# A change to a kernel

A Trainium2 kernel in Tile for eight cores. Each change is traced through the code before it is run; then its result is given, and at the end why.

## The inputs

From the reference program:

~~~python
D_MODEL = 1024
BATCH = 1
SEQ = 512
DEPTH = 2
N_HEADS_A = 8
D_COMP_A = 32
D_V_A = 2 * D_COMP_A
WIDTH_A = N_HEADS_A * D_V_A
ROPE_DIMS = D_COMP_A // 4
ROPE_THETA = 500000.0
Q_BLOCK = 128
WIDTH_B = 512
CONV_WIDTH = 31
N_GROUPS_C = 4
GROUP_C = 128
WIDTH_C = N_GROUPS_C * GROUP_C
N_BRANCH = 3
IN_WIDTH = 3 * WIDTH_A + 2 * WIDTH_B + WIDTH_C
D_FF = -(-8 * D_MODEL // (3 * 256)) * 256
EPS = 1e-6
kernel_name = 'hybrid_diffattn_conformer_fnet_gated'
_drawn_inputs = setup_float32
def setup_float32(seed: int = 0) -> dict:
    key = jax.random.key(0)
    ks = jax.random.split(key, 24)
    f32 = jnp.float32
    L, D = DEPTH, D_MODEL
    def nrm(k, shape, scale):
        return jax.random.normal(k, shape, f32) * scale
    return {
        'x': nrm(ks[0], (BATCH, SEQ, D), 1.0),
        'norm1_g': 1.0 + nrm(ks[1], (L, D), 0.02),
        'w_in': nrm(ks[2], (L, D, IN_WIDTH), D ** -0.5),
        'qnorm_g': 1.0 + nrm(ks[3], (L, D_COMP_A), 0.02),
        'knorm_g': 1.0 + nrm(ks[4], (L, D_COMP_A), 0.02),
        'lambda_q1': nrm(ks[5], (L, D_COMP_A), 0.1),
        'lambda_k1': nrm(ks[6], (L, D_COMP_A), 0.1),
        'lambda_q2': nrm(ks[7], (L, D_COMP_A), 0.1),
        'lambda_k2': nrm(ks[8], (L, D_COMP_A), 0.1),
        'subln_g': 1.0 + nrm(ks[9], (L, D_V_A), 0.02),
        'w_proj_a': nrm(ks[10], (L, WIDTH_A, D), WIDTH_A ** -0.5),
        'conv_w': nrm(ks[11], (L, CONV_WIDTH, WIDTH_B), CONV_WIDTH ** -0.5),
        'conv_b': nrm(ks[12], (L, WIDTH_B), 0.02),
        'conv_ln_g': 1.0 + nrm(ks[13], (L, WIDTH_B), 0.02),
        'conv_ln_b': nrm(ks[14], (L, WIDTH_B), 0.02),
        'w_proj_b': nrm(ks[15], (L, WIDTH_B, D), WIDTH_B ** -0.5),
        'w_proj_c': nrm(ks[16], (L, WIDTH_C, D), WIDTH_C ** -0.5),
        'w_gate': nrm(ks[17], (L, D, N_BRANCH * D), D ** -0.5),
        'b_gate': nrm(ks[18], (L, N_BRANCH * D), 0.02),
        'w_out': nrm(ks[19], (L, D, D), D ** -0.5),
        'norm2_g': 1.0 + nrm(ks[20], (L, D), 0.02),
        'w_ffn_in': nrm(ks[21], (L, D, 2 * D_FF), D ** -0.5),
        'w_ffn_out': nrm(ks[22], (L, D_FF, D), D_FF ** -0.5),
    }
def setup_float32(seed=0):
    import zlib
    import numpy as np
    out = dict(_drawn_inputs(seed))
    spreads = {}
    factors = {'qnorm_g': 4.694,
     'knorm_g': 6.361,
     'lambda_k2': 3.086,
     'subln_g': 4.676,
     'conv_b': 3.154,
     'conv_ln_g': 5.307,
     'conv_ln_b': 5.81,
     'b_gate': 8.0,
     'norm2_g': 3.223}
    for name, (base, spread) in spreads.items():
        noise = np.random.default_rng([zlib.crc32(name.encode()), seed]).standard_normal(out[name].shape)
        drawn = base * np.exp(spread * noise) if base else spread * noise
        out[name] = __import__('jax').numpy.asarray(drawn.astype(out[name].dtype))
    for name, factor in factors.items():
        out[name] = (out[name] * factor).astype(out[name].dtype)
    return out
def setup_inputs():
    return {k: jnp.asarray(v).astype(jnp.bfloat16) for k, v in setup_float32(0).items()}
~~~

## The kernel

This version passes the check below. Parts that the changes do not touch are left out, as marked.

~~~python
import math
import numpy as np
import ml_dtypes
import concourse.bass as bass
from concourse import mybir
AF = mybir.ActivationFunctionType
ALU = mybir.AluOpType
AX = mybir.AxisListType
BF = mybir.dt.bfloat16
F32 = mybir.dt.float32
I32 = mybir.dt.int32
EPS = 1e-6
E = mybir.EngineType
S = 512
NC_ = 2
T = S // NC_
NB = T // 128
DFF = 2816
FC = DFF // 8
NEWTON = 2
def input_shard_spec():
    return {}
def _consts():
# ... lines 24 to 38 left out
    C = (np.cos(an) * nrm).reshape(4, 128, 2, 256)
# ... lines 40 to 43 left out
def kernel(tc, ins, outs):
# ... lines 45 to 52 left out
    V, A, PE, GP = nc.vector, nc.scalar, nc.tensor, nc.gpsimd
    with tc.sbuf_pool(name="w", bufs=1) as wp, tc.sbuf_pool(name="wk", bufs=2) as wk, tc.sbuf_pool(name="w1", bufs=1) as w1, \
# ... lines 55 to 57 left out
        def mm_t(shape, dt=F32):
            return pmm.tile(shape, dt, name="mm", tag="mm")
        def at_t(shape, dt=F32):
            return pat.tile(shape, dt, name="at", tag="at")
        def sm_t(shape, dt=F32):
            return psm_.tile(shape, dt, name="sm", tag="sm")
        rb = {}
        for l in range(2):
            for c in range(NC_):
                for n in ("ab", "mg", "x2", "a2"):
                    rb[n, l, c] = rb[n, 0, c] if l else wp.tile([128, 8, T], BF, name=f"r_{n}{c}")
                rb["s2", l, c] = wp.tile([128, 8, NB], F32, name=f"r_s2{l}{c}")
            rb["fr", l] = rb["fr", 0] if l else wp.tile([128, 8, 256], BF, name="r_fr")
            rb["cs", l] = wp.tile([128, 8, 8], F32, name=f"r_cs{l}")
        for c in range(NC_):
            rb["x3", c] = wp.tile([128, 8, T], BF, name=f"r_x3{c}")
            rb["s3", c] = wp.tile([128, 8, NB], F32, name=f"r_s3{c}")
        NSEM = 2 * (5 * NC_ + 2 + NC_) + 3 * NC_ + 8
        with tc.collective(replica_groups=G8, shared_outs=[t[:] for t in {id(t): t for t in rb.values()}.values()], sems=NSEM) as cc:
            sem_it = iter(cc.sems)
            def xchg(dst, src, **kw):
                sm = next(sem_it)
                inc = cc.remote_dma_broadcast_einops(dst, src, remote_sem=sm, **kw)
                cc.wait_inc(sm, inc, acquire=[dst])
            x = ins["x"]
            xts = [wk.tile([128, NB, 1024], BF, name=f"xt{i}", tag="ao") for i in range(2)]
# ... lines 84 to 86 left out
            def ld(**kw):
                hold(nc.sync.dma_start(**kw))
            gd = GP.dma_start
            W = [{}, {}]
            held = []
            def hold(dma):
                for after in held:
                    tc.add_manual_dep(dma.ins, after.ins.name, mybir.DependencyInfo(mybir.DependencyClass.Sync, mybir.DependencyReason.DATA), reason="load order")
            def load_win(l):
                w = W[l]["win"] = wp.tile([128, 8, 448], BF, name=f"win{l}", tag="win")
                wv = ins["w_in"][l].rearrange("(k p) f -> p k f", p=128)
                for i in range(5):
                    ld(out=w[:, :, 64 * i:64 * i + 64], in_=wv[:, :, bass.ds(pid * 64 + 512 * i, 64)])
                    if i == 1 and l == 0:
                        ld(out=xts[1][:], in_=xv[:, NB:2 * NB, :])
                        ld(out=rowq[:, 0:64], in_=ins["qnorm_g"].rearrange("l e -> (l e)").unsqueeze(0))
                        ld(out=rowq[:, 64:128], in_=ins["knorm_g"].rearrange("l e -> (l e)").unsqueeze(0))
                ld(out=w[:, :, 320:448], in_=wv[:, :, bass.ds((pid // 2) * 128 + 2560, 128)])
            def load_wg(l):
                w = W[l]["wg"] = wp.tile([128, 8, 384], BF, name=f"wg{l}", tag="wg")
                wv = ins["w_gate"][l].rearrange("(k p) f -> p k f", p=128)
                for b in range(3):
                    ld(out=w[:, :, 128 * b:128 * b + 128], in_=wv[:, :, bass.ds(pid * 128 + 1024 * b, 128)])
            def load_proj(l):
                w = W[l]
                w["wab"] = wp.tile([128, 8, 128], BF, name=f"wab{l}", tag="wab")
                w["wc"] = wp.tile([128, 4, 128], BF, name=f"wc{l}", tag="wc")
                ld(out=w["wab"][0:64], in_=ins["w_proj_a"][l].rearrange("(k p) f -> p k f", p=64)[:, :, own])
                ld(out=w["wab"][64:128], in_=ins["w_proj_b"][l].rearrange("(k p) f -> p k f", p=64)[:, :, own])
                ld(out=w["wc"][:], in_=ins["w_proj_c"][l].rearrange("(k p) f -> p k f", p=128)[:, :, own])
            def load_wo(l):
                w = W[l]["wo"] = wp.tile([128, 8, 128], BF, name=f"wo{l}", tag="wo")
                ld(out=w[:], in_=ins["w_out"][l].rearrange("(k p) f -> p k f", p=128)[:, :, own])
            def load_wfi(l):
                w = W[l]["wfi"] = wp.tile([128, 8, 704], BF, name=f"wfi{l}", tag="wfi")
                wv = ins["w_ffn_in"][l].rearrange("(k p) f -> p k f", p=128)
                ld(out=w[:, :, 0:FC], in_=wv[:, :, bass.ds(pid * FC, FC)])
                ld(out=w[:, :, FC:2 * FC], in_=wv[:, :, bass.ds(pid * FC + DFF, FC)])
            def load_wfo(l):
                w = W[l]["wfo"] = wp.tile([128, 3, 1024], BF, name=f"wfo{l}", tag="wfo")
                wv = ins["w_ffn_out"][l]
                ld(out=w[:, 0:2, :], in_=wv[bass.ds(pid * FC, 256), :].rearrange("(i p) f -> p i f", p=128))
                ld(out=w[0:96, 2, :], in_=wv[bass.ds(pid * FC + 256, 96), :])
            sm = wp.tile([32, 128], BF, name="smalls")
            V.memset(sm[:], 0.0)
            smg = wp.tile([8, 128], BF, name="smg")
            rowq = wp.tile([1, 128], BF, name="rowq")
            row = wk.tile([1, 384], BF, name="row", tag="l2")
            cbt = wp.tile([128, 578], BF, name="cbt")
# ... lines 136 to 143 left out
            cosd_t = wp.tile([128, 64], F32, name="cosd_t")
            ld(out=cosd_t[:], in_=cfd[:, :])
            cosd = cosd_t[:].rearrange("p (b t e) -> p b t e", b=4, t=2)
            kT = wp.tile([128, 2, 512], BF, name="kT")
            qT = wp.tile([128, 2, 512], BF, name="qT")
            GP.memset(kT[96:97, :, :], 1.0)
            vt = wp.tile([128, 4, 72], BF, name="vt")
            GP.memset(vt[:, :, 64:65], 1.0)
            gpad = wp.tile([128, 544], BF, name="gpad")
            GP.memset(gpad[:], 0.0)
            mxt = [wp.tile([128, 2 * NB, 32], BF, name=f"mxt{i}") for i in range(2)]
            for i in range(2):
                GP.memset(mxt[i][:], 0.0)
            cwt = wp.tile([62, 64], BF, name="cwt")
# ... lines 158 to 167 left out
            tab = wp.tile([128, 4, 512], BF, name="tab")
            xo_tok = wk.tile([128, 4, 128], BF, name="xo_tok", tag="l2")
# ... lines 170 to 174 left out
            def run(g, n=10 ** 6):
                for _ in range(n):
                    if next(g, None) is None:
                        break
            def later(n, g):
                for _ in range(n):
                    yield 1
                yield from g
            def steps(g, n):
                for _ in range(n):
                    if next(g, None) is None:
                        return
                    yield 1
            def chain(*fs):
                for f in fs:
                    yield from (f() if callable(f) else f)
            def par(*gens):
                gens = list(gens)
                while gens:
                    gens = [g for g in gens if next(g, None) is not None]
            def rsqrt(v, y, n):
                u = wk.tile([128, n], F32, name=f"rs_u{n}")
                V.tensor_scalar(y.bitcast(I32), v.bitcast(I32), -0.5, float(0x5F3759DF), op0=ALU.mult, op1=ALU.add)
                yield 1
                for _ in range(NEWTON):
                    V.scalar_tensor_tensor(u[:], y, -0.5, y, op0=ALU.mult, op1=ALU.mult)
                    yield 1
                    V.tensor_tensor(u[:], u[:], v, op=ALU.mult)
                    yield 1
                    V.scalar_tensor_tensor(y, u[:], 1.5, y, op0=ALU.add, op1=ALU.mult)
                    yield 1
            def hilo(h, cols, n, scale):
                V.tensor_scalar(h[:, 0, :], cols, scale, None, op0=ALU.mult)
                yield 1
                V.scalar_tensor_tensor(h[:, 1, :], cols, scale, h[:, 0, :], op0=ALU.mult, op1=ALU.subtract)
                yield 1
            def hl_t(n):
                return wk.tile([128, 2, n], BF, name=f"hl{n}", tag=f"hl{n}")
            def spread(ps, h, b, P):
                for i in range(2):
                    PE.matmul(ps, h[:, i, b:b + 1].to_broadcast([128, P]), ident, start=(i == 0), stop=(i == 1))
            def bcast(h, n, dst):
                ps = sm_t([128, n * 128])
                for b in range(n):
                    spread(ps[:, b * 128:(b + 1) * 128], h, b, 128)
                A.activation(dst, ps[:], AF.Copy)
            warm = wk.tile([128, 1], F32, name="warm")
            V.memset(warm[:], 0.0)
            A.activation(warm[:], warm[:], AF.Exp)
            wz = wp.tile([128, 512], BF, name="wz")
            V.memset(wz[:], 0.0)
            def busy(ps, n):
                N = ps.shape[-1]
                for _ in range(n):
                    PE.matmul(ps, wz[:, 0:128], wz[:, 0:N], start=True, stop=True)
# ... lines 230 to 233 left out
            g1 = wp.tile([128, 8], F32, name="g1")
            V.tensor_copy(g1[:], psg[:])
            vxp = wp.tile([128, 4], F32, name="vxp")
            vx = wp.tile([128, 4], F32, name="vx0")
            rs0 = wp.tile([128, 4], F32, name="rs0")
            rbc0 = wp.tile([128, 512], F32, name="rbc0")
            wq_hi = w1.tile([128, 8, 128], BF, name="wq_hi")
            wq_lo = w1.tile([128, 8, 128], BF, name="wq_lo")
            w0 = W[0]["win"]
            def x_in(c):
                for h in range(2):
                    ps = at_t([128, 4, T], BF)
                    for k in range(4):
                        for b in range(NB):
                            PE.transpose(ps[:, k, b * 128:(b + 1) * 128], xts[c][:, b, (4 * h + k) * 128:(4 * h + k + 1) * 128], ident)
                    V.tensor_copy(rb["x3", c][:, 4 * h:4 * h + 4, :], ps[:])
            def x_g(c, ks):
                for k in ks:
                    if c:
                        GP.tensor_scalar(rb["x2", 0, c][:, k, :], rb["x3", c][:, k, :], g1[:, k:k + 1], None, op0=ALU.mult)
                    else:
                        A.activation(rb["x2", 0, c][:, k, :], rb["x3", c][:, k, :], AF.Copy, scale=g1[:, k:k + 1])
            def x_stat(c):
                for b in range(NB):
                    junk = wk.tile([128, 1024], BF, name="junk", tag="l1")
                    A.activation(junk[:], xts[c][:, b, :], AF.Square, accum_out=vxp[:, c * NB + b:c * NB + b + 1])
            def x_vx(c):
                V.tensor_scalar(vx[:, c * NB:(c + 1) * NB], vxp[:, c * NB:(c + 1) * NB], 1.0 / 1024, EPS, op0=ALU.mult, op1=ALU.add)
            def w_hilo(k):
                A.activation(wq_hi[:, k, :], w0[:, k, 0:128], AF.Copy, scale=g1[:, k:k + 1])
                V.scalar_tensor_tensor(wq_lo[:, k, :], w0[:, k, 0:128], g1[:, k:k + 1], wq_hi[:, k, :], op0=ALU.mult, op1=ALU.subtract)
            gqk = wp.tile([128, 2, 4, 32], F32, name="gqk")
            def gqk_in():
                prow = sm_t([128, 128])
                PE.matmul(prow[:], ones[0:1, :], rowq[:], start=True, stop=True)
                for l in range(2):
                    V.tensor_copy(gqk[:, l].rearrange("p (a b) e -> p a b e", a=2),
                                  prow[:].rearrange("p (a l e) -> p l a e", a=2, l=2)[:, l].unsqueeze(2).to_broadcast([128, 2, 2, 32]))
            smT = wp.tile([128, 32], F32, name="smT")
            smh = wp.tile([128, 32], F32, name="smh")
            nlam = wp.tile([128, 2], F32, name="nlam")
            sgt = wp.tile([128, 2, 64], F32, name="sgt")
            dgw = []
            def small_params():
                psm = sm_t([128, 32], BF)
                PE.transpose(psm[:], sm[:], ident[0:32, 0:32])
                V.tensor_copy(smT[:], psm[:])
                V.tensor_scalar(smh[:], psm[:], 0.5, None, op0=ALU.mult)
                V.tensor_copy(smT[0:64, 17:23], smT[64:128, 17:23])
                V.tensor_copy(smh[0:64, 17:23], smh[64:128, 17:23])
            taps = wp.tile([128, 2, 16], BF, name="taps")
            GP.memset(taps[64:128, :, 15:16], 0.0)
            def tap_params():
                pt = sm_t([128, 2, 31])
                for h in range(2):
                    PE.matmul(pt[64 * h:64 * h + 64].rearrange("p l t -> p (l t)"), cwt[:], ident[0:62, 0:62], start=True, stop=True)
                V.tensor_scalar(taps[0:64], pt[0:64, :, 0:31:2], 0.5, None, op0=ALU.mult)
                V.tensor_scalar(taps[64:128, :, 0:15], pt[64:128, :, 1:31:2], 0.5, None, op0=ALU.mult)
            def tap_diag(l):
                d = wp.tile([128, 16, 64], BF, name=f"dgw{l}")
                GP.tensor_tensor(d[:], eye2.unsqueeze(1).to_broadcast([128, 16, 64]),
                                 taps[:, l, :].unsqueeze(2).to_broadcast([128, 16, 64]), op=ALU.mult)
                dgw.append(d)
            def lam_params():
                prow = mm_t([128, 384])
                PE.matmul(prow[:], ones[0:1, :], row[:], start=True, stop=True)
                rowb = wk.tile([128, 384], F32, name="rowb", tag="l1")
                A.activation(rowb[:], prow[:], AF.Copy)
                yield 1
                lamp = wk.tile([128, 2, 64], F32, name="lamp")
                rl = rowb[:, 128:384].rearrange("p (i t e) -> p i t e", i=2, t=2)
                V.tensor_tensor(lamp[:], rl[:, :, 0], rl[:, :, 1], op=ALU.mult)
                lams = wk.tile([128, 4], F32, name="lams")
                V.tensor_reduce(lams[:], lamp[:].rearrange("p i (l e) -> p (i l) e", l=2), axis=AX.X, op=ALU.add)
                yield 1
                lame = wk.tile([128, 4], F32, name="lame")
# ... lines 310 to 315 left out
            xo = [wk.tile([128, T], F32, name=f"xo0_{c}", tag=f"xr{c}") for c in range(NC_)]
            def x_own():
                ps = sm_t([128, 512], BF)
                for b in range(4):
                    PE.transpose(ps[:, b * 128:(b + 1) * 128], xo_tok[:, b, :], ident)
                for c in range(NC_):
                    A.activation(xo[c][:], ps[:, c * T:(c + 1) * T], AF.Copy)
# ... lines 323 to 328 left out
            def qk_in(l, c):
                w, X = W[l], xq[c]
                P1 = mm_t([128, NB, 128])
                for b in range(NB):
                    for k in range(8):
                        lt = X[:, k, b * 128:(b + 1) * 128]
                        if l == 0:
                            PE.matmul(P1[:, b, :], lt, wq_hi[:, k, :], start=(k == 0), stop=False)
                            PE.matmul(P1[:, b, :], lt, wq_lo[:, k, :], start=False, stop=(k == 7))
                        else:
                            PE.matmul(P1[:, b, :], lt, w["win"][:, k, 0:128], start=(k == 0), stop=(k == 7))
                return P1
            def qk_sq(P1):
                sq = wk.tile([128, NB, 128], F32, name="qk_sq")
                A.activation(sq[:], P1[:], AF.Square)
                return sq
            def qk_chain(l, c, P1, sq, qk3):
                b0 = c * NB
                t1 = wk.tile([128, NB, 4, 32], F32, name="qk_t1")
                ra = wk.tile([128, NB, 4, 8], F32, name="ra")
                rb_ = wk.tile([128, NB, 4, 8], F32, name="rbb")
                cw = cosd[:, b0:b0 + NB]
                def rope():
                    V.tensor_tensor(ra[:], t1[:, :, :, 0:8], cw[:, :, 0].unsqueeze(2).to_broadcast([128, NB, 4, 8]), op=ALU.mult)
                    yield 1
                    V.tensor_tensor(rb_[:], t1[:, :, :, 0:8], cw[:, :, 1].unsqueeze(2).to_broadcast([128, NB, 4, 8]), op=ALU.mult)
                    yield 1
                    V.tensor_tensor(t1[:, :, :, 0:4], ra[:, :, :, 0:4], rb_[:, :, :, 4:8], op=ALU.subtract)
                    yield 1
                    V.tensor_tensor(t1[:, :, :, 4:8], ra[:, :, :, 4:8], rb_[:, :, :, 0:4], op=ALU.add)
                    yield 1
# ... lines 360 to 362 left out
                ms = wk.tile([128, NB, 4], F32, name="qk_ms")
# ... lines 364 to 372 left out
                rq = wk.tile([128, NB * 4], F32, name="rq")
# ... lines 374 to 376 left out
                qf = wk.tile([128, NB * 4, 32], F32, name="qf")
# ... lines 378 to 387 left out
            def q3_t(c):
                return wk.tile([128, NB, 4, 96], BF, name=f"qk3{c}", tag="qk3")
            def tk(c, qk3):
                for t_, dstT in ((1, kT), (0, qT)):
                    pk = at_t([128, 2, T], BF)
                    for j in range(2):
                        for b in range(NB):
                            PE.transpose(pk[0:96, j, b * 128:(b + 1) * 128], qk3[:, b, 2 * t_ + j, :], ident)
                    if t_:
                        V.tensor_copy(dstT[0:96, :, c * T:(c + 1) * T], pk[0:96])
                    else:
                        A.activation(dstT[0:96, :, c * T:(c + 1) * T], pk[0:96], AF.Copy)
            def v_in(l, c):
                w, X = W[l], xin[c]
                Pv = mm_t([128, NB, 64])
                for b in range(NB):
                    for k in range(8):
                        PE.matmul(Pv[:, b, :], X[:, k, b * 128:(b + 1) * 128], w["win"][:, k, 128:192], start=(k == 0), stop=(k == 7))
                return Pv
            def v_post(c, Pv):
                V.tensor_tensor(vt[:, c * NB:(c + 1) * NB, 0:64], Pv[:], rsc[c].unsqueeze(2).to_broadcast([128, NB, 64]), op=ALU.mult)
            def glu_pe(l, c):
                w, X = W[l], xin[c]
                P3 = mm_t([128, T])
                for k in range(8):
                    PE.matmul(P3[:], w["win"][:, k, 192:320], X[:, k, :], start=(k == 0), stop=(k == 7))
                return P3
            def glu_a(c, P3):
                sg = wk.tile([128, T], F32, name="glu_s")
                V.tensor_tensor(sg[:], P3[:], rbc[c], op=ALU.mult)
                th = wk.tile([64, T], F32, name="glu_t")
                A.activation(th[:], sg[64:128, :], AF.Tanh, scale=0.5)
                return sg, th
            def glu_b(c, sg, th):
                V.scalar_tensor_tensor(gpad[0:64, 15 + c * T:15 + (c + 1) * T], th[:], 1.0, sg[0:64, :], op0=ALU.add, op1=ALU.mult)
                A.activation(gpad[64:128, 14 + c * T:14 + (c + 1) * T], gpad[0:64, 15 + c * T:15 + (c + 1) * T], AF.Copy)
            def four_in(l, c):
                four_act(c, four_pe(l, c))
            def four_pe(l, c):
                w, X = W[l], xin[c]
                P2 = mm_t([128, NB, 128])
                for b in range(NB):
                    for k in range(8):
                        PE.matmul(P2[:, b, :], X[:, k, b * 128:(b + 1) * 128], w["win"][:, k, 320:448], start=(k == 0), stop=(k == 7))
                return P2
            def four_act(c, P2):
                rs, b0 = rsc[c], c * NB
                for b in range(NB):
                    A.activation(ft[:, b0 + b, :], P2[:, b, :], AF.Copy, scale=rs[:, b:b + 1])
            def conv(l, cvs):
                P4 = mm_t([128, T])
                busy(P4[:], 3)
                for j in range(16):
                    for c in range(2):
                        PE.matmul(P4[64 * c:64 * c + 64, :], dgw[l][:, j, :], gpad[:, 2 * j + c * T:2 * j + (c + 1) * T], start=(j == 0), stop=(j == 15))
                    yield 1
                cv = w1.tile([128, T], F32, name="cv")
                cvb = w1.tile([128, T], BF, name="cvb")
                cq = w1.tile([128, T], BF, name="cq")
# ... lines 447 to 449 left out
                A.activation(cv[:], P4[:], AF.Identity, bias=cbias)
                cvs.append((cv, cvb, cq))
            def conv_stat(l, cvb, cq):
                pst = sm_t([128, NB, 2, 2])
                for b in range(NB):
                    f = slice(b * 128, b * 128 + 128)
                    PE.matmul(pst[:, b, 0, :], cvb[:, f], hsel, start=True, stop=True)
                    PE.matmul(pst[:, b, 1, :], cq[:, f], hsel, start=True, stop=True)
                cst = wk.tile([128, 8], F32, name="cst")
                li_ = V.tensor_scalar(cst[:].rearrange("p (c b t) -> p c b t", c=2, b=NB), pst[:].rearrange("p b t c -> p c b t"), 1.0 / 512, None, op0=ALU.mult)
                xchg(rb["cs", l][:], cst[:], repeat="R p f -> S p R f")
                held[:] = [li_]
                load_wfi(l)
                load_wfo(l)
            def fourier(l):
                P5 = mm_t([128, 512])
                for b in range(4):
                    PE.matmul(P5[:], ft[:, b, :], tab[:, b, :], start=(b == 0), stop=(b == 3))
                yield 1
                fab = w1.tile([128, 512], BF, name="fab")
                A.activation(fab[:], P5[:], AF.Copy)
                yield 1
                P6 = mm_t([128, 256])
                PE.matmul(P6[:], CcT, fab[:, 0:256], start=True, stop=False)
                PE.matmul(P6[:], nScT, fab[:, 256:512], start=False, stop=True)
                frp = wk.tile([128, 256], BF, name="frp")
                A.activation(frp[:], P6[:], AF.Copy)
                xchg(rb["fr", l][:], frp[:], repeat="R p f -> S p R f")
            def ln_chain(l):
                tt = GP.tensor_tensor
                red = wk.tile([128, 8], F32, name="ln_red")
                V.tensor_reduce(red[:], rb["cs", l][:].rearrange("p r f -> p f r"), axis=AX.X, op=ALU.add)
                rv = red[:].rearrange("p (b t) -> p b t", t=2)
                lv = wk.tile([128, 4], F32, name="ln_v")
                lrm = wk.tile([128, 8], F32, name="ln_m")
# ... lines 485 to 487 left out
                u = wk.tile([128, 4], F32, name="ln_u")
# ... lines 489 to 498 left out
            def ln_apply(l, cv):
                ps = sm_t([128, 2, T])
                busy(ps[:].rearrange("p a f -> p (a f)"), 1)
                for i in range(2):
                    for b in range(4):
                        spread(ps[64 * (b // 2):64 * (b // 2) + 64, i, (b % 2) * 128:(b % 2) * 128 + 128], lnh, 4 * i + b, 64)
                yield 1
                yn = w1.tile([128, T], F32, name="yn")
# ... lines 507 to 511 left out
                yt = w1.tile([128, T], F32, name="yt")
                A.activation(yt[:], yn[:], AF.Tanh)
                yield 1
                for c in range(NC_):
                    p = slice(64 * c, 64 * c + 64)
                    V.scalar_tensor_tensor(pay_ab[c][64:128, :], yt[p, :], 1.0, yn[p, :], op0=ALU.add, op1=ALU.mult)
                    yield 1
            def attn_s(c, b, mx, pool):
                for j in range(2):
                    pS = pool([128, 512])
                    PE.matmul(pS[:], qT[0:96, j, (c * NB + b) * 128:(c * NB + b + 1) * 128], kT[0:96, j, :], start=True, stop=True)
                    V.tensor_reduce(mx[:, j, b:b + 1], pS[:], axis=AX.X, op=ALU.max)
                    yield 1
            def attn_x(c, mx):
                V.tensor_scalar(mxt[c][:, :, 0], mx[:].rearrange("p j b -> p (j b)"), -1.0, None, op0=ALU.mult)
            def attn_m(c):
                pq = sm_t([128, 2, T], BF)
                for j in range(2):
                    for b in range(NB):
                        PE.transpose(pq[96:128, j, b * 128:(b + 1) * 128], mxt[c][:, j * NB + b, :], ident)
                return pq
            def attn_r(c, pq):
                V.tensor_copy(qT[96:97, :, c * T:(c + 1) * T], pq[96:97])
            def pexp_t(j):
                return wk.tile([128, 4, T], BF, name=f"pexp{j}")
            def attn_eg(c, j, pe_):
                for kp in range(2):
                    pT = at_t([128, 2, T])
                    for i in range(2):
                        kb = 2 * kp + i
                        PE.matmul(pT[:, i, :], kT[0:97, j, kb * 128:(kb + 1) * 128], qT[0:97, j, c * T:(c + 1) * T], start=True, stop=True)
                    A.activation(pe_[:, 2 * kp:2 * kp + 2, :], pT[:], AF.Exp, scale=32 ** -0.5)
                    yield 1
            def attn_e(c, j):
                pe_ = pexp_t(j)
                run(attn_eg(c, j, pe_))
                return pe_
            def attn_pv(c, j, pe_, po):
                for b in range(NB):
                    for kb in range(4):
                        PE.matmul(po[:, b, j, 0:65], pe_[:, kb, b * 128:(b + 1) * 128], vt[:, kb, 0:65], start=(kb == 0), stop=(kb == 3))
            def attn_n(l, c, po, ab_):
                rsm = wk.tile([128, NB, 2], F32, name="rsm")
# ... lines 555 to 558 left out
                aa = wk.tile([128, NB, 2, 64], F32, name="aa")
                V.tensor_tensor(aa[:], po[:, :, :, 0:64], rsm[:].unsqueeze(3).to_broadcast([128, NB, 2, 64]), op=ALU.mult)
                yield 1
                a0 = wk.tile([128, NB, 64], F32, name="a0")
                V.tensor_tensor(a0[:], aa[:, :, 0], aa[:, :, 1], op=ALU.add)
                yield 1
                asq = wk.tile([128, NB, 64], F32, name="asq")
                am = wk.tile([128, NB], F32, name="am")
                for b in range(NB):
                    A.activation(asq[:, b, :], a0[:, b, :], AF.Square, accum_out=am[:, b:b + 1])
                a1 = wk.tile([128, NB, 64], F32, name="a1")
# ... lines 570 to 573 left out
                ar = wk.tile([128, NB], F32, name="ar")
# ... lines 575 to 577 left out
            def attn_out(l, c, ab_):
                pa = (sm_t if c else at_t)([128, T], BF)
                for b in range(NB):
                    PE.transpose(pa[0:64, b * 128:(b + 1) * 128], ab_[:, b, :], ident)
                V.tensor_copy(pay_ab[c][0:64, :], pa[0:64, :])
            def send_ab(l, c):
                xchg(rb["ab", l, c][:], pay_ab[c][:], repeat="R p f -> S p R f")
            def po_t(shape):
                return ppo.tile(shape, F32, name="po", tag="po")
            def gzs(l, gs, P7):
                for g, p in zip(gs, P7):
                    gate_post(l, *g, p)
                    yield 1
            def gate_pe(l, c, br, pool=None):
                P7 = (pool or at_t)([128, T])
                for k in range(8):
                    PE.matmul(P7[:], W[l]["wg"][:, k, br * 128:(br + 1) * 128], xin[c][:, k, :], start=(k == 0), stop=(k == 7))
                return P7
            def gate_post(l, c, br, P7):
                gz = wk.tile([128, T], F32, name="gz")
                V.tensor_tensor(gz[:], P7[:], rbc[c], op=ALU.mult)
                A.activation(gts[c][:, br, :], gz[:], AF.Tanh, scale=0.5, bias=smh[:, 11 + 3 * l + br:12 + 3 * l + br])
            def gz(l, c, P7, br0=0):
                for i in range(len(P7)):
                    gate_post(l, c, br0 + i, P7[i])
                    yield 1
                    yield 1
            def proj_c(l, c):
                yc = mm_t([128, T])
                for g in range(4):
                    PE.matmul(yc[:], W[l]["wc"][:, g, :], rb["fr", l][:, 2 * g + c, :], start=(g == 0), stop=(g == 3))
                return yc
            def gated(c, i, y):
                m_ = wk.tile([128, T], F32, name=f"mrg{i}")
                V.scalar_tensor_tensor(m_[:], gts[c][:, i, :], 1.0, y[:], op0=ALU.add, op1=ALU.mult)
                return m_
            def proj(l, c):
                w = W[l]
                rab = rb["ab", l, c]
                ya, yb = mm_t([128, T]), mm_t([128, T])
                for R in range(8):
                    PE.matmul(ya[:], w["wab"][0:64, R, :], rab[0:64, R, :], start=(R == 0), stop=(R == 7))
                    PE.matmul(yb[:], w["wab"][64:128, R, :], rab[64:128, R, :], start=(R == 0), stop=(R == 7))
                return ya, yb
            def gated_ab(c, ya, yb):
                m0 = gated(c, 0, ya)
                m1 = gated(c, 1, yb)
                V.tensor_tensor(m0[:], m0[:], m1[:], op=ALU.add)
                return m0
            def merge(l, c, m0, yc):
                m2 = gated(c, 2, yc)
                mgp = wk.tile([128, T], BF, name="mgp")
                V.tensor_tensor(mgp[:], m0[:], m2[:], op=ALU.add)
                xchg(rb["mg", l, c][:], mgp[:], repeat="R p f -> S p R f")
            def wout(l, c, P8):
                for R in range(8):
                    PE.matmul(P8[:], W[l]["wo"][:, R, :], rb["mg", l, c][:, R, :], start=(R == 0), stop=(R == 7))
                xo2 = wk.tile([128, T], F32, name=f"xo2_{l}{c}", tag=f"xr{c}")
                V.scalar_tensor_tensor(xo2[:], P8[:], 0.5, xown[c], op0=ALU.mult, op1=ALU.add)
                x2p = wk.tile([128, T], BF, name="x2p")
                A.activation(x2p[:], xo2[:], AF.Copy, scale=smT[:, 9 + l:10 + l])
                xchg(rb["x2", l, c][:], x2p[:], repeat="R p f -> S p R f")
                return xo2
            def stat_sq(x):
                xsq = wk.tile([128, T], BF, name="xsq")
                A.activation(xsq[:], x, AF.Square)
                return xsq
            def stat(xsq, dst, pool=sm_t):
                pst = pool([128, NB])
                for b in range(NB):
                    PE.matmul(pst[:, b:b + 1], xsq[:, b * 128:(b + 1) * 128], ones[:, 0:1], start=True, stop=True)
                st = wk.tile([128, NB], F32, name="st2")
                i = V.tensor_copy(st[:], pst[:])
                xchg(dst[:], st[:], repeat="R p f -> S p R f")
                held[:] = [i]
            def rstd(src, v, r, h, scale):
                V.tensor_reduce(v[:], src[:].rearrange("p r f -> p f r"), axis=AX.X, op=ALU.add)
                yield 1
                V.tensor_scalar(v[:], v[:], 1.0 / 1024, EPS, op0=ALU.mult, op1=ALU.add)
                yield 1
                yield from rsqrt(v[:], r[:], NB)
                yield from hilo(h, r[:], NB, scale)
            def vr_t(name):
                return wp.tile([128, NB], F32, name=f"v_{name}"), wp.tile([128, NB], F32, name=f"r_{name}"), hl_t(NB)
            def rstd_b(h, name):
                o = wp.tile([128, T], F32, name=f"rb_{name}")
                bcast(h, NB, o[:])
                return o
            def ffn_in(l, c, i, nb=0):
                X, w = rb["x2", l, c], W[l]["wfi"]
                M = 128 if i < 2 else 96
                pg = (at_t if c else mm_t)([128, 2, T])
                busy(pg[:].rearrange("p a f -> p (a f)"), nb)
                for j in range(2):
                    for k in range(8):
                        o = j * FC + i * 128
                        PE.matmul(pg[0:M, j, :], w[:, k, o:o + M], X[:, k, :], start=(k == 0), stop=(k == 7))
                return pg
            def ffn_act(i, mid, pg, r2h):
                M = 128 if i < 2 else 96
                zh = wk.tile([128, T], F32, name="zh")
                V.tensor_tensor(zh[0:M], pg[0:M, 0, :], r2h[0:M, :], op=ALU.mult)
                zt = wk.tile([128, T], F32, name="zt")
                A.activation(zt[0:M], zh[0:M], AF.Tanh)
                yield 1
                V.scalar_tensor_tensor(zt[0:M], zt[0:M], 1.0, zh[0:M], op0=ALU.add, op1=ALU.mult)
                yield 1
                V.tensor_tensor(mid[0:M, i, :], zt[0:M], pg[0:M, 1, :], op=ALU.mult)
                yield 1
            def ffn_out(l, c, mid, last=[]):
                w = W[l]["wfo"]
                ao = wk.tile([128, 8, T] if l == 0 else [128, NB, 8, 128], BF, name=f"ao{l}", tag="ao")
                for q in range(4):
                    pf = (mm_t, at_t)[q % 2]([128, 512])
                    j = -1
                    for i in [i for _ in range(2 - l) for i in range(3)]:
                        M = 128 if i < 2 else 96
                        if l == 0:
                            j += i == 0
                            mb = 2 * q + j
                            PE.matmul(pf[:, j * T:(j + 1) * T], w[0:M, i, mb * 128:(mb + 1) * 128], mid[0:M, i, :], start=(i == 0), stop=(i == 2))
                        else:
                            b, h = q // 2, q % 2
                            PE.matmul(pf[:], mid[0:M, i, b * 128:(b + 1) * 128], w[0:M, i, h * 512:(h + 1) * 512], start=(i == 0), stop=(i == 2))
                    o = ao[:, 2 * q:2 * q + 2, :] if l == 0 else ao[:, q // 2, 4 * (q % 2):4 * (q % 2) + 4, :]
                    o = o.rearrange("p a f -> p (a f)")
                    if q == 3 and l and c:
                        last[:] = [V.tensor_copy(o[:, 0:256], pf[:, 0:256])]
                        A.activation(o[:, 256:512], pf[:, 256:512], AF.Copy)
                    elif q % 2:
                        last[:] = [V.tensor_copy(o, pf[:])]
                    else:
                        A.activation(o, pf[:], AF.Copy)
                    yield 1
# ... lines 712 to 716 left out
            def ffn_out_b(mid):
                w = W[0]["wfo"]
                ao = wk.tile([128, NB, 8, 128], BF, name="ao0b", tag="ao")
                for q in range(4):
                    b, h = q // 2, q % 2
                    pf = (mm_t, at_t)[q % 2]([128, 4, 128])
                    for j in range(4):
                        for i in range(3):
                            M = 128 if i < 2 else 96
                            mb = 4 * h + j
                            PE.matmul(pf[:, j, :], w[0:M, i, mb * 128:(mb + 1) * 128], mid[0:M, i, b * 128:(b + 1) * 128], start=(i == 0), stop=(i == 2))
                    if q % 2:
                        V.tensor_copy(ao[:, b, 4 * h:4 * h + 4, :], pf[:])
                    else:
                        A.activation(ao[:, b, 4 * h:4 * h + 4, :], pf[:], AF.Copy)
                    yield 1
                    if h:
                        xchg(rb["a2", 0, 1][:, :, b * 128:(b + 1) * 128], ao[:, b], rearrange="R p S f -> S p R f")
            def next_x_b(b, x3, xsq, r2h, xo2):
                f = slice(b * 128, b * 128 + 128)
                l3 = mm_t([128, 128])
                for R in range(8):
                    PE.matmul(l3[:], ident, rb["a2", 0, 1][:, R, f], start=(R == 0), stop=(R == 7))
                l4 = wk.tile([128, 128], F32, name="l4b")
                V.scalar_tensor_tensor(l4[:], l3[:], 2.0, r2h[:, f], op0=ALU.mult, op1=ALU.mult)
                V.tensor_tensor(x3[:, f], l4[:], xo2[:, f], op=ALU.add)
                x3p = wk.tile([128, 128], BF, name="x3pb")
                A.activation(x3p[:], x3[:, f], AF.Copy, scale=smT[:, 8:9])
                xchg(rb["x3", 1][:, :, f], x3p[:], repeat="R p f -> S p R f")
                A.activation(xsq[:, f], x3[:, f], AF.Square)
            def ffn_sum(l, c):
                l3 = mm_t([128, T])
                for R in range(8):
                    PE.matmul(l3[:], ident, rb["a2", l, c][:, R, :], start=(R == 0), stop=(R == 7))
                return l3
            def next_x(c, l3, r2h, xo2):
                l4 = wk.tile([128, T], F32, name="l4")
                V.scalar_tensor_tensor(l4[:], l3[:], 2.0, r2h[:], op0=ALU.mult, op1=ALU.mult)
                x3 = wk.tile([128, T], F32, name=f"x3o_{c}", tag=f"xr{c}")
                V.tensor_tensor(x3[:], l4[:], xo2[:], op=ALU.add)
                x3p = wk.tile([128, T], BF, name="x3p")
                i = A.activation(x3p[:], x3[:], AF.Copy, scale=smT[:, 8:9])
                xchg(rb["x3", c][:], x3p[:], repeat="R p f -> S p R f")
                return x3
            def tok_b(xo2):
                xb = wk.tile([128, T], BF, name="xb")
                A.activation(xb[:], xo2[:], AF.Copy)
                return xb
            def tok_x(xb):
                px = ppo.tile([128, NC_, NB, 128], BF, name="po", tag="po")
                for c in range(NC_):
                    for b in range(NB):
                        PE.transpose(px[:, c, b, :], xb[c][:, b * 128:(b + 1) * 128], ident)
                xk = wk.tile([128, NC_, NB, 128], F32, name="xtk", tag="rbx")
                A.activation(xk[:], px[:], AF.Copy)
                return [xk[:, c] for c in range(NC_)]
            def final(c, b, r2, xk):
                l3 = (at_t if b else mm_t)([128, 128])
                for R in range(8):
                    PE.matmul(l3[:], ident, rb["a2", 1, c][:, R, b * 128:(b + 1) * 128], start=(R == 0), stop=(R == 7))
                fo = wk.tile([128, 128], BF, name="fo")
                V.scalar_tensor_tensor(fo[:], l3[:], r2[:, b:b + 1], xk[:, b, :], op0=ALU.mult, op1=ALU.add)
                rfo = rb["mg", 1, c][:].rearrange("p r f -> p (r f)").rearrange("p (b r f) -> p b r f", b=NB, r=8)[:, b]
                xchg(rfo, fo[:], repeat="R p f -> S p R f")
                t0 = c * T + b * 128
                outs_q.append((t0, rfo))
            def flush(after=None):
                for t0, rfo in outs_q:
                    d = nc.sync.dma_start(out=out[0, t0:t0 + 128, :], in_=rfo.rearrange("p r f -> p (r f)"))
                    held[:] = [after] if after is not None else []
                    hold(d)
                outs_q.clear()
            outs_q = []
            lnh = wp.tile([128, 2, 8], BF, name="lnh")
            def mixers(l, gl1, fill, fill2=None, gate1=iter(())):
                mx = [wk.tile([128, 2, NB], F32, name=f"mx{c}") for c in range(2)]
# ... lines 793 to 798 left out
                cg = conv(l, cvs)
                run(cg, 3 if l else 4)
                attn_r(0, attn_m(0))
                run(attn_s(1, 0, mx[1], at_t))
                pe0 = pexp_t(0)
                eg = attn_eg(0, 0, pe0)
                run(eg, 1)
                run(attn_s(1, 1, mx[1], mm_t))
                attn_x(1, mx[1])
                if fill2:
# ... lines 809 to 816 left out
                po0 = ppo.tile([128, NB, 2, 72], F32, name="po", tag="po")
                attn_pv(0, 0, pe0, po0)
                pe0 = attn_e(1, 0)
                attn_pv(0, 1, pe1, po0)
                pe1 = attn_e(1, 1)
                run(gate1, 1)
                ab0 = wk.tile([128, NB, 64], BF, name="attb")
                ab1 = wk.tile([128, NB, 64], BF, name="attb")
                n0 = attn_n(l, 0, po0, ab0)
                run(n0, 3)
                ln_chain(l)
                run(n0, 2)
                run(gate1)
                f6 = fourier(l)
                gs = [(0, 0), (0, 1), (0, 2), (1, 0), (1, 1), (1, 2)] if l == 0 else [(0, 2), (1, 0), (1, 1), (1, 2)]
                P7 = [gate_pe(l, *gs[0], pool=mm_t)]
                po1 = ppo.tile([128, NB, 2, 72], F32, name="po", tag="po")
                attn_pv(1, 0, pe0, po1)
                attn_pv(1, 1, pe1, po1)
                if l == 0:
                    four_in(l, 0)
                    four_in(l, 1)
                else:
                    run(f6, 1)
                n1 = attn_n(l, 1, po1, ab1)
                par(n0, later(2, gzs(l, gs, P7[:1])), later(3, steps(n1, 5)))
                la = ln_apply(l, cv)
                run(la, 1)
                attn_out(l, 0, ab0)
                if l:
                    run(f6)
                    P7.append(gate_pe(l, *gs[1], pool=mm_t))
                run(f6, 2)
                P7.append(gate_pe(l, *gs[len(P7)]))
                par(steps(la, 3), steps(n1, 5))
                run(la, 1)
                send_ab(l, 0)
                run(f6)
                if l:
                    gate_post(l, *gs[1], P7[1])
                P7.append(gate_pe(l, *gs[len(P7)]))
                run(la)
                run(n1)
                attn_out(l, 1, ab1)
                if l:
                    busy(mm_t([128, T])[:], 4)
                send_ab(l, 1)
                if l == 0:
                    gate_post(l, *gs[1], P7[1])
                    busy(mm_t([128, T])[:], 3)
                gate_post(l, *gs[2], P7[2])
                ya, yb = proj(l, 0)
                m0 = gated_ab(0, ya, yb)
                if l == 0:
                    P7.append(gate_pe(l, *gs[3]))
                merge(l, 0, m0, proj_c(l, 0))
                gate_post(l, *gs[3], P7[3])
                if l == 0:
                    P7.append(gate_pe(l, *gs[4], pool=po_t))
                    gate_post(l, *gs[4], P7[4])
                    P7.append(gate_pe(l, *gs[5]))
                    gate_post(l, *gs[5], P7[5])
                ya, yb = proj(l, 1)
                yc = proj_c(l, 1)
                m0 = gated_ab(1, ya, yb)
                merge(l, 1, m0, yc)
            def layer_tiles():
                return (w1.tile([128, 4, 128], BF, name="ft"), [w1.tile([128, T], BF, name=f"pay_ab{c}") for c in range(NC_)],
                        [w1.tile([128, 3, T], F32, name=f"gts{c}") for c in range(NC_)])
            def second_half(l):
                vr = [vr_t(f"{l}2{c}") for c in range(2)]
                xo2, sq = [], []
                P8 = [mm_t([128, T]) for c in range(2)]
                if l:
                    busy(P8[0][:], 4)
                xo2.append(wout(l, 0, P8[0]))
                sq.append(stat_sq(xo2[0][:]))
                busy(P8[1][:], 8)
                stat(sq[0], rb["s2", l, 0])
                xo2.append(wout(l, 1, P8[1]))
                sq.append(stat_sq(xo2[1][:]))
                xb = [tok_b(xo2[c]) for c in range(2)] if l else None
                mids = [wk.tile([128, 3, T], BF, name=f"mid{c}") for c in range(2)]
                pg0 = ffn_in(l, 0, 0, 2)
                run(rstd(rb["s2", l, 0], vr[0][0], vr[0][1], vr[0][2], 0.5))
                stat(sq[1], rb["s2", l, 1], at_t)
                if l == 0:
                    load_win(1)
                    load_wg(1)
                r2h = [rstd_b(vr[0][2], f"{l}20")]
                xk = tok_x(xb) if l else None
                r1 = rstd(rb["s2", l, 1], vr[1][0], vr[1][1], vr[1][2], 0.5)
                pg1 = ffn_in(l, 0, 1)
                A0 = [ffn_act(i, mids[0], pg, r2h[0]) for i, pg in ((0, pg0), (1, pg1))]
                run(A0[0], 1)
                run(r1, 3)
                par(A0[0], steps(r1, 2))
                pg2 = ffn_in(l, 0, 2)
                A0.append(ffn_act(2, mids[0], pg2, r2h[0]))
                run(A0[1], 1)
                par(A0[1], r1)
                run(A0[2], 1)
                pg0 = ffn_in(l, 1, 0)
                r2h.append(rstd_b(vr[1][2], f"{l}21"))
                run(A0[2])
                a0 = ffn_act(0, mids[1], pg0, r2h[1])
                run(a0, 1)
                fo = ffn_out(l, 0, mids[0])
                run(fo, 2)
                run(a0)
                run(fo)
                pg1 = ffn_in(l, 1, 1)
                pg2 = ffn_in(l, 1, 2)
                A1 = [ffn_act(1, mids[1], pg1, r2h[1]), ffn_act(2, mids[1], pg2, r2h[1])]
                if l:
                    run(A1[0], 2)
                    run(A1[1], 1)
                    run(A1[0])
                    final(0, 0, vr[0][1], xk[0])
                    run(A1[1])
                    final(0, 1, vr[0][1], xk[0])
                else:
                    par(A1[0], later(1, A1[1]))
                l3 = ffn_sum(l, 0) if l == 0 else None
                return xo2, vr, r2h, mids, xk, l3
            ft, pay_ab, gts = layer_tiles()
# ... lines 943 to 956 left out
            x_g(0, range(4))
            P1.append(qk_in(0, 1))
            q3 = [q3_t(0), q3_t(1)]
            qc = [qk_chain(0, 0, P1[0], sq[0], q3[0])]
            par(steps(qc[0], 6), xr)
            sq.append(qk_sq(P1[1]))
            qc.append(qk_chain(0, 1, P1[1], sq[1], q3[1]))
            x_g(0, range(4, 8))
            bcast(h0, 4, rbc0[:])
            lam = lam_params()
            run(lam, 1)
            x_g(1, range(8))
            tap_diag(0)
# ... lines 970 to 972 left out
            def glu0():
                g0 = glu_a(0, gl0)
                yield 1
                v_post(0, Pv0)
                yield 1
                glu_b(0, *g0)
            gg = glu0()
            par(qc[0], steps(qc[1], 7), later(4, steps(lam, 1)))
            run(gg, 2)
            tk(0, q3[0])
            run(qc[1])
            run(gg)
            gl1 = glu_pe(0, 1)
            busy(mm_t([128, T])[:], 6)
            tk(1, q3[1])
            g1_ = glu_a(1, gl1)
            def glu1():
                glu_b(1, *g1_)
            def fill0():
                v_post(1, v_in(0, 1))
            mixers(0, glu1, fill0, lambda: (small_params(), run(lam)))
            x_own()
            xo2, vr, r2h, mids, _, l3 = second_half(0)
            x3 = [next_x(0, l3, r2h[0], xo2[0])]
            fo = ffn_out_b(mids[1])
            run(fo, 2)
            stat(stat_sq(x3[0][:]), rb["s3", 0])
            run(fo)
            xq = xin = [rb["x3", c][:] for c in range(2)]
            ft, pay_ab, gts = layer_tiles()
            vr3 = [vr_t(f"3{c}") for c in range(2)]
            vxc, rsc, rbc = [v[0][:] for v in vr3], [v[1][:] for v in vr3], []
            P1 = [qk_in(1, 0)]
# ... lines 1006 to 1010 left out
            x3.append(wk.tile([128, T], F32, name="x3o_1", tag="xr1"))
            sq3 = wk.tile([128, T], BF, name="xsq")
# ... lines 1013 to 1016 left out
            next_x_b(1, x3[1], sq3, r2h[1], xo2[1])
            busy(mm_t([128, T])[:], 8)
            par(rc, steps(qc, 4))
            stat(sq3, rb["s3", 1])
            load_proj(1)
            load_wo(1)
            rbc.append(rstd_b(vr3[0][2], "30")[:])
            run(qc, 3)
            v_post(0, Pv0)
            P1.append(qk_in(1, 1))
            sq.append(qk_sq(P1[1]))
            g0 = glu_a(0, gl0)
            run(qc)
# ... lines 1030 to 1039 left out
            Pv1 = v_in(1, 1)
            P7 = [gate_pe(1, 0, 0)]
            par(rc, steps(qc, 5))
            gate_post(1, 0, 0, P7[0])
            rbc.append(rstd_b(vr3[1][2], "31")[:])
            run(qc)
            g1_ = glu_a(1, gl1)
            tk(1, q3[1])
            glu_b(1, *g1_)
            xown = [x3[0][:], x3[1][:]]
            def glu1():
                P7.append(four_pe(1, 1))
            def fill1():
                four_act(1, P7[1])
                v_post(1, Pv1)
            def gate1():
                P7.append(gate_pe(1, 0, 1, pool=mm_t))
                yield 1
                gate_post(1, 0, 1, P7[2])
            mixers(1, glu1, fill1, None, gate1())
            xo2, vr, r2h, mids, xk, l3 = second_half(1)
            flush()
# ... lines 1062 to 1066 left out
~~~

## The check

Each version is built for the chip and then run in the instruction-level simulator with its race detector on. The run must end, and the outputs must be finite and agree with the reference within bounds. A version can fail by a data race, a semaphore race, a deadlock, NaN or inf, wrong values, a read of memory that it has not written, or a refusal by the build. The simulator fills memory that was never written with NaN and refuses most reads of bytes that still belong to an earlier tile. Tile gives a tile its slot at its first write; tiles of one tag take their slots in the order in which the code first writes them, while other ready work may be reordered; a deadlock over slots is found when the kernel is built. The race detector takes semaphore waits and drains, with what follows from them, as order. Queue order serves between TensorE's matmuls and transposes, except in the row-tile case below; on another engine it does not order a compute instruction's write after an earlier compute instruction's read, whatever the distance. It also counts as data races, when nothing orders them, two engines on one PSUM bank and 32-partition quadrant, reads included; two matmuls from different row tiles of one tiling mode into one bank and quadrant; and two Pool instructions in which different Q7 cores both read or both write the same 16 partitions, the cores being counted from each operand's start partition. A wait on an engine's compute instruction covers its earlier compute instructions. Most reads of SBUF or PSUM bytes last written under another tensor's name are refused, padding included.

## Change 1, to the kernel above

~~~diff
--- before.py
+++ after.py
@@ -828,7 +828,7 @@
                 run(n0, 2)
                 run(gate1)
                 f6 = fourier(l)
-                gs = [(0, 0), (0, 1), (0, 2), (1, 0), (1, 1), (1, 2)] if l == 0 else [(0, 2), (1, 0), (1, 1), (1, 2)]
+                gs = [(0, 1), (0, 2), (1, 0), (1, 1), (1, 2)][l:]
                 P7 = [gate_pe(l, *gs[0], pool=mm_t)]
                 po1 = ppo.tile([128, NB, 2, 72], F32, name="po", tag="po")
                 attn_pv(1, 0, pe0, po1)
@@ -862,20 +862,18 @@
                     busy(mm_t([128, T])[:], 4)
                 send_ab(l, 1)
                 if l == 0:
+                    busy(mm_t([128, T])[:], 3)
                     gate_post(l, *gs[1], P7[1])
-                    busy(mm_t([128, T])[:], 3)
                 gate_post(l, *gs[2], P7[2])
                 ya, yb = proj(l, 0)
                 m0 = gated_ab(0, ya, yb)
+                merge(l, 0, m0, proj_c(l, 0))
                 if l == 0:
-                    P7.append(gate_pe(l, *gs[3]))
-                merge(l, 0, m0, proj_c(l, 0))
+                    P7.append(gate_pe(l, *gs[3], pool=po_t))
+                    P7.append(gate_pe(l, *gs[4]))
                 gate_post(l, *gs[3], P7[3])
                 if l == 0:
-                    P7.append(gate_pe(l, *gs[4], pool=po_t))
                     gate_post(l, *gs[4], P7[4])
-                    P7.append(gate_pe(l, *gs[5]))
-                    gate_post(l, *gs[5], P7[5])
                 ya, yb = proj(l, 1)
                 yc = proj_c(l, 1)
                 m0 = gated_ab(1, ya, yb)
@@ -983,14 +981,17 @@
             run(qc[1])
             run(gg)
             gl1 = glu_pe(0, 1)
-            busy(mm_t([128, T])[:], 6)
+            P7 = gate_pe(0, 0, 0, pool=po_t)
             tk(1, q3[1])
             g1_ = glu_a(1, gl1)
+            def gate0():
+                gate_post(0, 0, 0, P7)
+                yield 1
             def glu1():
                 glu_b(1, *g1_)
             def fill0():
                 v_post(1, v_in(0, 1))
-            mixers(0, glu1, fill0, lambda: (small_params(), run(lam)))
+            mixers(0, glu1, fill0, lambda: (small_params(), run(lam)), gate0())
             x_own()
             xo2, vr, r2h, mids, _, l3 = second_half(0)
             x3 = [next_x(0, l3, r2h[0], xo2[0])]
~~~

### Trace

1. The diff, hunk by hunk.
   - `gs` becomes `[(0, 1), (0, 2), (1, 0), (1, 1), (1, 2)][l:]`. It decides which (c, br) pairs `gate_pe` and `gate_post` handle.
   - In layer 0, `busy(mm_t(...), 3)` moves ahead of `gate_post(l, *gs[1], P7[1])`.
   - `merge(l, 0, ...)` moves ahead of the remaining layer 0 gates. `gs[3]` now takes a `po` tile and `gs[4]` an `at` tile. Both are written before either is posted, and the `gs[5]` lines go.
   - Before `mixers(0, ...)`, a `busy` of six matmuls into an `mm` tile is replaced by `P7 = gate_pe(0, 0, 0, pool=po_t)`. A generator `gate0` posts it and is passed as `gate1`.

2. Is each gate still computed once, under the right index?
   - Layer 0 has five entries. `P7` starts with `gs[0]=(0,1)`. The append after `run(f6, 2)` has len 1 and takes `gs[1]=(0,2)`; the next has len 2 and takes `gs[2]=(1,0)`.
   - `gzs(l, gs, P7[:1])` posts (0,1). Indices 1 and 2 are posted before `proj(l, 0)`. Then `P7[3]` is (1,1) and `P7[4]` is (1,2), each posted under its own index. `gate0` supplies (0,0), so all six parts of `gts` are written.
   - Layer 1: `[1:]` leaves (0,2), (1,0), (1,1), (1,2), exactly the old list. (0,0) and (0,1) come from `gate_post(1, 0, 0, P7[0])` and the layer 1 `gate1`.
   - Counts and indices agree.

3. Does `merge(l, 0, ...)` read a part of `gts[0]` not yet written? `gated_ab(0)` reads parts 0 and 1, and `merge` reads part 2. Part 0 is posted at `run(gate1, 1)`, part 1 in the `par` line, part 2 by `gate_post(l, *gs[1], P7[1])`. All three precede the reads, and the moved gates write only `gts[1]`.

4. Does `gate0` see the right `P7`? The closure looks the name up in `kernel`. It is rebound by `P7 = [gate_pe(1, 0, 0)]` only after `mixers(0, ...)` has run, and the list inside `mixers` is local. `run(gate1, 1)` performs the post and stops at `yield 1`; the later `run(gate1)` merely exhausts the generator.

5. What does the early post read, and who wrote it?
   - `gate_post(0, 0, 0, P7)` reads `rbc[0]`, which `glu_a(0, gl0)` already read before this point, and `smh[:, 11:12]` as bias. `smh` is written by `small_params`, which is the `fill2` lambda.
   - Could the post be traced ahead of it? `if fill2:` stands before `po0 = ppo.tile(...)`, and `run(gate1, 1)` comes after both `attn_e` calls. The body under `if fill2:` is partly left out, yet its place precedes the post.
   - `V.tensor_scalar(smh[:], psm[:], 0.5, ...)` writes all 32 columns on 128 partitions, so column 11 is defined. Tile then tracks the read after the write.
   - The output `gts[0]` comes from `layer_tiles()`, run well before.

6. What does the early `gate_pe` read? `xin[0]` is what `glu_pe` and `v_in` use, written by `x_g(0, ...)`. `W[0]["wg"]` needs `load_wg(0)`, whose call is in lines left out; only that is unseen. Shapes are legal: 128 by 128 stationary, 256 fp32 output columns = 1 KiB, within one bank, `start` at k=0 and `stop` at k=7.

7. Can the `po` tag deadlock? The pool's `bufs` is left out, so the tightest case, one slot, is tried.
   - Layer 0 first writes are `P7` (gate 0,0), `po0`, `po1`, then `P7[3]`.
   - `attn_pv(0, 0, pe0, po0)` must wait until `P7` is read, and that read, `V.tensor_tensor(gz[:], P7[:], rbc[c], ...)`, is traced later, after `attn_e(1, 1)`. Is it a cycle? The vector read needs `P7`, `rbc[0]` and a `gz` slot; nothing in it needs `po0`. VectorE work between the two points is also absent: `attn_e` uses PE and ScalarE, `attn_pv` PE alone. Even with queues held to code order, VectorE reaches the read and frees the slot.
   - The `gz` slot itself waits on nothing, since this is its first use in the layer. The following tanh needs `smh`, whose chain uses `sm` and not `po`.
   - `po1` waits for `attn_n(0)` reading `po0`, as before. `P7[3]` waits for `attn_n(1)`, whose `run(n1)` stands earlier in the code. No cycle closes.

8. The other PSUM tags.
   - `mm`: the six-matmul `busy` tile disappears, so there is one first write fewer. The three-matmul `busy` remains before `ya` and `yb`, only ahead of a post that reads an `at` tile.
   - `at`: `P7[1]` and `P7[2]` are posted before `P7[4]` is written, where formerly another gate stood between; pressure falls. `P7[3]` and `P7[4]` live together but in different tags, and both are released by vector reads that need nothing later.
   - Distinct live tiles never share a bank under Tile. Readers are VectorE, which may read PSUM, with a single PSUM input `P7` and `rbc` in SBUF.

9. Could a remote write hit `rb["x2", 0, c]` while a moved gate matmul still reads it? That buffer is also the destination of `wout`'s exchange, so peers write it.
   - A peer's `wout(0, 1)` needs this core's `mg` for c=1. That payload comes from `merge(l, 1, m0, yc)`, after `gated` on all three parts of `gts[1]`. Each part comes from a tanh of `gz`, from a vector read of its `P7`, from the matmul on `xin[1]`. Hence gates (1,1) and (1,2) have finished reading before the send.
   - For c=0, `merge(l, 0)` needs part 0, which depends on the new early `P7`. The gates moved behind that merge read only `xin[1]`, so the earlier send exposes no reader.

10. Semaphores. No `xchg` is added or removed, and `merge(0)` still precedes `merge(1)`; therefore `next(sem_it)` hands out the same sequence. The removed `busy` has no waiter. `held` is untouched.

11. Weighing. No fault followed from the printed lines. The riskiest access is the early bias read of `smh`, closed by `if fill2:` standing before `run(gate1, 1)`; next is the `po` slot, closed by the VectorE read of `P7` depending on nothing in `po0`. The residue is unseen: where `load_wg(0)` is called. The forecast is that the version passes.

Verdict before the run: it passes the check (chance of passing: 90 in 100).

### Result

The version passed the check.

## Why change 1 passed

A near version read memory that it had not written, or went out of bounds:

~~~text
concourse.bass_interp.WorkerFailure: Worker process crashed during simulation: 1 (exit code 1), 2 (exit code 1), 3 (exit code 1), 4 (exit code 1), 5 (exit code 1), 6 (exit code 1), 7 (exit code 1), 8 (exit code 1)
Worker 1 raised RuntimeError: Attempt to read data for sbuf tensor smh_234 (id: 58) accessed memory that's uninitialized
(The other workers' errors are in this exception's `raised`, and on stderr.)
~~~

From that version to this one:

~~~diff
--- before.py
+++ after.py
@@ -982,13 +982,15 @@
             run(gg)
             gl1 = glu_pe(0, 1)
-            P7 = gate_pe(0, 0, 0, pool=mm_t)
+            P7 = gate_pe(0, 0, 0, pool=po_t)
             tk(1, q3[1])
             g1_ = glu_a(1, gl1)
-            gate_post(0, 0, 0, P7)
+            def gate0():
+                gate_post(0, 0, 0, P7)
+                yield 1
             def glu1():
                 glu_b(1, *g1_)
             def fill0():
                 v_post(1, v_in(0, 1))
-            mixers(0, glu1, fill0, lambda: (small_params(), run(lam)))
+            mixers(0, glu1, fill0, lambda: (small_params(), run(lam)), gate0())
             x_own()
             xo2, vr, r2h, mids, _, l3 = second_half(0)
~~~

The riskiest access is the bias read in `gate_post`: `A.activation(gts[c][:, br, :], gz[:], AF.Tanh, scale=0.5, bias=smh[:, 11 + 3 * l + br:12 + 3 * l + br])`. In the printed lines its source, column 11 for this gate, is written only by `small_params()`, through `V.tensor_scalar(smh[:], psm[:], 0.5, ...)`, and that function runs inside the lambda passed to `mixers` as `fill2`.

The near version called `gate_post(0, 0, 0, P7)` straight after `g1_ = glu_a(1, gl1)`, before `mixers(0, ...)`. Tile takes dependencies from the traced order, so that read had no earlier writer to wait for, and the simulator answered "Attempt to read data for sbuf tensor smh_234 ... accessed memory that's uninitialized".

Here the call sits in `gate0`, whose body starts only at `run(gate1, 1)`, below `if fill2:`. The read then follows the write and is ordered after it.

Holding the gate's PSUM result that long is the price. `pool=po_t` puts it in the `po` tag, ahead of `po0`. Its release is `V.tensor_tensor(gz[:], P7[:], rbc[c], op=ALU.mult)`, traced after `run(gate1, 1)` begins and needing nothing from `po0`, so even one slot would not close a cycle.

The trace in hindsight. The forecast was right. Step 5 decided it: the `smh` read, here placed after `if fill2:`, is the one on which the near version failed. Step 7 is sound on the `po` slot.

One false step. Step 6 says of `load_wg(0)` that "only that is unseen"; the layer 0 binding of `xin` is in left-out lines too. The conclusion is unaffected. Step 8 on the remaining `busy` is loosely worded but not false: it stands ahead of two posts, `gs[1]` and `gs[2]`, of which only the first is new, and both read `at` tiles.

Step 6 rested on the unseen call of `load_wg(0)`, step 5 on the partly omitted body under `if fill2:`, and step 7 on an unprinted slot count, met by trying one slot. The pass settles those doubts for the simulator; the chip is not run.

To carry over. When a computation is moved earlier, check each side operand, such as an activation's bias, for a writer traced before the new place; where a generator or lambda defers the call, find the line that starts it.
